# A change to a kernel

A Trainium2 kernel in raw Bass. Each change is traced through the code before it is run; then its result is given, and at the end why.

## The inputs

From the reference program:

~~~python
D_MODEL = 1024
BATCH = 1
SEQ = 256
DEPTH = 2
DEC_BATCH = 8
DEC_SEQ = 8
PAST_LEN = 1024
PAGE_SIZE = 128
N_A_LAYERS = DEPTH // 2
N_B_LAYERS = DEPTH - N_A_LAYERS
POOL_WINDOWS = (2, 4, 8, 16)
N_POOL_GROUPS = len(POOL_WINDOWS)
POOL_GROUP_DIM = D_MODEL // N_POOL_GROUPS
POOL_STATE = max(POOL_WINDOWS) - 1
N_HEADS = 16
HEAD_DIM = D_MODEL // N_HEADS
N_KV_HEADS = 4
HEADS_PER_KV = N_HEADS // N_KV_HEADS
CMP_BLOCK = 32
CMP_STRIDE = 16
CMP_HIDDEN = 2 * HEAD_DIM
SEL_BLOCK = 64
N_SEL = 16
WINDOW = 512
Q_BLOCK = 128
SEL_Q_BLOCK = 64
N_PAGED_SLOTS = 4
ROPE_THETA = 10000.0
SCALE = HEAD_DIM ** -0.5
N_GROUPS = 4
EXPERTS_PER_GROUP = 4
N_EXPERTS = N_GROUPS * EXPERTS_PER_GROUP
D_EXPERT = 512
TOP_K_INNER = 2
EPS = 1e-6
NEG = -1e30
TINY = 1e-30
BIG = 1e4
kernel_name = 'yoco_pool_nsa_hmoe_step'
~~~

The reference program's inputs, by name, type and shape:

~~~text
x_prompt: float32 [1, 256, 1024]
x_sample: float32 [8, 8, 1024]
state_pool: float32 [1, 8, 15, 1024]
cache_kv: float32 [80, 128, 4, 4, 64]
page_table: int32 [8, 8]
state_win: float32 [8, 512, 2, 4, 64]
norm_mix: float32 [2, 1024]
norm_ffn: float32 [2, 1024]
pool_w: float32 [1, 4, 256, 256]
pool_scale: float32 [1, 1024]
kv_norm: float32 [1024]
w_kv: float32 [1024, 1536]
k_norm: float32 [3, 64]
cmp_pe: float32 [2, 32, 64]
cmp_w1: float32 [2, 2048, 128]
cmp_b1: float32 [2, 128]
cmp_w2: float32 [2, 128, 64]
w_qg: float32 [1, 1024, 1072]
q_norm: float32 [1, 64]
w_o: float32 [1, 1024, 1024]
router_group: float32 [2, 1024, 4]
router_expert: float32 [2, 1024, 16]
w_gate_up: float32 [2, 16, 1024, 1024]
w_down: float32 [2, 16, 512, 1024]
~~~

## The kernel

This version passes the check below. Parts that the changes do not touch are left out, as marked.

~~~python
from contextlib import ExitStack, contextmanager
import concourse.bass as bass
from concourse import mybir
F32 = mybir.dt.float32
F32R = mybir.dt.float32r
I32 = mybir.dt.int32
ALU = mybir.AluOpType
ACT = mybir.ActivationFunctionType
AX = mybir.AxisListType
P = 128
D = 1024
KD = D // P
SEQ, NSEQ, STEPS = 256, 8, 8
NEWTOK = NSEQ * STEPS
TOK = SEQ + NEWTOK
TILE_ROWS = (P, P, NEWTOK)
NT = len(TILE_ROWS)
PAST, PAGE = 1024, 128
NPAGE = PAST // PAGE
WIN = 512
# ... lines 21 to 24 left out
HD, NH, NKV = 64, 16, 4
# ... lines 26 to 31 left out
NSB = PAST // SELB + 1
NE, NG, EPG, FE = 16, 4, 4, 512
CAP = 64
# ... lines 35 to 38 left out
NCONST = {"C": 0, "CA": 0}
# ... lines 40 to 48 left out
ARENA = 45152
class Map:
    WKV, WQG = 0, 12288
# ... lines 52 to 54 left out
    QROPE = 31248
    XT2 = 35344
# ... lines 57 to 78 left out
    RAW = (25360, 40528)
    SEL = (19216, 34384)
    HIDB = 29456
    CV = HIDB + 2 * 256
    PC = CV + 2 * NKV * HD
    DIAG = PC + 2 * 64
    PT = DIAG + 2 * P
    PROW = (QBR + 512, PT + 14 * P)
    CHUNKS = 34384
    GIVEN = 44640
    WO = 33664
    PTC = HEADS
    PTP = PTC + 2 * NKV * P + NKV * HD
    PP = 25088
class Steps:
    def __init__(self, eng, sem, base=0):
        self.eng, self.sem, self.n, self.base = eng, sem, 0, base
    def add(self, ins):
        ins.then_inc(self.sem, 1)
        self.n += 1
        self.eng.wait_ge(self.sem, self.base + self.n)
def build(nc, I, O):
    with ExitStack() as ctx:
        def sb(name, shape, dtype=F32):
            return ctx.enter_context(nc.sbuf_tensor(name, shape, dtype))
        M = {}
        M["H"] = sb("residual", [P, NT, D])
        M["C"] = sb("constants", [P, NCONST["C"]])
        M["gT"] = sb("gainsT", [P, 5, KD])
        M["stat"] = sb("row_stats", [P, 64])
        M["gates"] = sb("gates", [P, NT, 3 * NH])
        M["pages"] = sb("page_ids", [1, NSEQ * NPAGE], I32)
        M["kgain"] = sb("compressed_key_gain", [P, 1])
        M["sems"] = []
# ... lines 113 to 118 stand in the diff
                pool_mixer(nc, I, O, M)
            ffn(nc, I, M, 0)
# ... lines 121 to 126 stand in the diff
        with weight_ring(nc, M, 1):
            ffn(nc, I, M, 1)
        store_result(nc, O, M)
@contextmanager
def region(nc, M, tag, words):
    with nc.sbuf_tensor("modelT_" + tag, [P, KD, TOK], F32) as XT, \
            nc.sbuf_tensor("arena_" + tag, [P, words], F32) as A:
        M["XT"], M["A"] = XT, A
        yield
        del M["XT"], M["A"]
def new_sem(nc, M, name):
    M["sems"].append(nc.alloc_semaphore(name))
    return M["sems"][-1]
def clear_sems(nc, M):
    nc.clear_and_free_semaphores(M["sems"])
    M["sems"] = []
    nc.all_engine_barrier()
def const(M, name, rows=P):
    table, at, w = CONST[name]
    return M[table][0:rows, at:at + w]
def row_sums(act, scratch, stat, src, summed, rooted, scaled):
    for i, rows in enumerate(TILE_ROWS):
        act.activation(scratch[0:rows, :], src[0:rows, i, :], ACT.Square,
                       accum_out=stat[0:rows, i:i + 1]).then_inc(summed, 1)
        act.wait_ge(summed, i + 1)
    act.wait_ge(scaled, 1)
    act.activation(stat[:, 8:8 + NT], stat[:, 4:4 + NT], ACT.Sqrt).then_inc(rooted, 1)
HIDDEN_FIRST = (2, 4, 6)
def pool_operands(M):
    A, at = M["A"], 6 * D
# ... lines 157 to 159 left out
    return A[:, 0:D], A[:, D:2 * D], A[:, 5 * D:6 * D], PM, PW
class Ahead:
    FREE = 10
    def __init__(self, nc, M):
        words = M["ring"][:, :, :, :].rearrange("p r a n -> p (r a n)")
        at = lambda unit, n: words[:, unit * 2 * D:unit * 2 * D + n]
        self.W1 = at(self.FREE + 4, 4096).rearrange("p (k h i n) -> p k h i n", k=2, h=2, i=8)
        self.RAW = [at(u, 4096).rearrange("p (g k n) -> p g k n", g=NPAGE, k=2) for u in (self.FREE + 2, self.FREE)]
# ... lines 168 to 189 stand in the diff
                    pe.wait_ge(self.copied, 2 * (s - 1) + kind + 1)
            n = NKV * NPAGE * (PAGE // CHUNK)
            at = M["ps"][6 + kind][:, 1 - half:1 - half + n].rearrange("p (g n c) -> p g n c", g=NKV, n=NPAGE)
            for i in range(4 * part, 4 * part + 4):
                rhs = self.RAW[s % 2][:, :, kind, i * 32:(i + 1) * 32].rearrange("p n (g c) -> p g n c", g=NKV)
# ... lines 195 to 198 left out
    def copy(self, nc, act, M, m, stage):
        act.wait_ge(self.hidden, m + 1)
        nc.scalar.copy(stage, M["ps"][6 + m % 2][:, 1:257]).then_inc(self.copied, 1)
    def store(self, sp, M, s, stage):
        sp.wait_ge(self.copied, 2 * s + 2)
        sp.dma_start(M["hidden_first"][s], stage).then_inc(self.stored, 16)
def pool_mixer(nc, I, O, M):
    A, H, XT, ps, ahead = M["A"], M["H"], M["XT"], M["ps"], M["ahead"]
    gain, pscale, SP, PM, PW = pool_operands(M)
    XN = A[:, 2 * D:5 * D].rearrange("p (i n) -> p i n", i=NT)
    at = 6 * D + NPOOL * NPM + NPOOL * 2 * GD
    scratch = A[:, at:at + D]
    prod = A[:, at + D:at + 2 * D]
    stat = M["stat"]
    S = STATE * NSEQ
    with ExitStack() as ctx:
        sem = lambda n: new_sem(nc, M, n)
        x_in = [sem(f"x_landed{i}") for i in range(NT)]
        gain_in, scale_in, mats_in, weights_in, consts_in = (sem("pool_gain_landed"), sem("pool_scale_landed"),
                                                             sem("pool_mats_landed"), sem("pool_weights_landed"),
                                                             sem("constants_landed"))
        cleared, summed, scaled, rooted = sem("stats_cleared"), sem("pool_summed"), sem("pool_scaled"), sem("pool_rooted")
        chain, xn_ready = sem("pool_chain"), sem("pool_xn_ready")
        mixed, mix_copied = sem("pool_mixed"), sem("pool_mix_copied")
        projected, added, stored = sem("pool_projected"), sem("pool_added"), sem("pool_stored")
        block = ctx.enter_context(nc.Block())
        @block.sync
        def _(sp):
            sp.dma_start(M["pages"][:, :], I["page_ids"]).then_inc(ahead.pages_in, 16)
            for i, rows in enumerate(TILE_ROWS):
                src = I["x_prompt"][0, i * P:(i + 1) * P, :] if i < 2 else \
                    I["x_sample"].rearrange("b t d -> (b t) d")
                sp.dma_start(H[0:rows, i, :], src).then_inc(x_in[i], 16)
# ... lines 232 to 238 stand in the diff
            sp.dma_start(PW, I["pool_w"][0].rearrange("g (k p) n -> p g k n", p=P)).then_inc(weights_in, 16)
# ... lines 240 to 248 stand in the diff
            sp.dma_start(O["new_pool_prompt"][0, 0], XN[P - STATE:P, 1, :]).then_inc(stored, 16)
# ... lines 250 to 259 stand in the diff
                act.wait_ge(x_in[i], 16)
                act.activation(scratch[0:rows, :], H[0:rows, i, :], ACT.Square, accum_out=stat[0:rows, i:i + 1]).then_inc(summed, 1)
                act.wait_ge(summed, n + 1)
            act.wait_ge(scaled, 1)
            act.activation(stat[:, 8:8 + NT], stat[:, 4:4 + NT], ACT.Sqrt).then_inc(rooted, 1)
            for c in range(KD):
                act.wait_ge(mixed, c + 1)
                nc.scalar.copy(XT[:, c, :], ps[c % 2][:, 0:TOK]).then_inc(mix_copied, 1)
        @block.vector
        def _(dve):
            st = Steps(dve, chain)
            V = nc.vector
            V.memset(stat[:, :], 1.0).then_inc(cleared, 1)
# ... lines 273 to 276 left out
            dve.wait_ge(summed, 2)
# ... lines 278 to 294 left out
        def _(pe):
# ... lines 296 to 309 left out
            pe.wait_ge(weights_in, 16)
            pe.wait_ge(mix_copied, KD)
            for i, rows in enumerate(TILE_ROWS):
                for half in range(2):
# ... lines 314 to 316 left out
                    for g in (2 * half, 2 * half + 1):
                        for k in range(2):
                            last = pe.matmul(ps[2 + n % 4][0:rows, (g % 2) * GD:(g % 2 + 1) * GD],
                                             XT[:, 2 * g + k, i * P:i * P + rows], PW[:, g, k, :],
                                             start=(k == 0), stop=(k == 1))
                    last.then_inc(projected, 1)
            ahead.hide(nc, pe, M, 6, 8)
def row_rstd(nc, dve, st, stat, summed, scaled, rooted, width):
    dve.wait_ge(summed, NT)
    nc.vector.tensor_scalar(stat[:, 4:4 + NT], stat[:, 0:NT], 1.0 / width, EPS, ALU.mult, ALU.add)\
# ... lines 327 to 380 stand in the diff
PAIRS = NE // 2
UNITS = KD + NF
RING = 16
EARLY = 5
BATCH = 8
NBATCH = NE // BATCH
BP = BATCH // 2
@contextmanager
def weight_ring(nc, M, layer):
    with nc.sbuf_tensor(f"weight_ring{layer}", [P, RING, 2, D], F32) as M["ring"]:
        M["unit_in"] = [new_sem(nc, M, f"ffn{layer}_unit_landed{n}") for n in range(RING)]
        M["unit_used"] = new_sem(nc, M, f"ffn{layer}_unit_used")
        yield
        del M["ring"]
def load_unit(sp, I, M, layer, n):
    pair, j = divmod(n, UNITS)
    if j < KD:
        e, at, src = 2 * pair + j // 4, 2 * P * (j % 4), I["w_gate_up"]
    else:
        e, at, src = 2 * pair + j % 2, 2 * P * ((j - KD) // 2), I["w_down"]
    sp.dma_start(M["ring"][:, n % RING], src[layer][e, at:at + 2 * P, :].rearrange("(a p) n -> p a n", p=P))\
        .then_inc(M["unit_in"][n % RING], 16)
def ffn(nc, I, M, layer):
    with ExitStack() as ctx:
        def sb(name, shape, dtype=F32):
            return ctx.enter_context(nc.sbuf_tensor(f"ffn{layer}_{name}", shape, dtype))
        R = {
            "comb": sb("weights", [P, NT, NE]), "comb_over": sb("weights_over", [P, NT, NE]),
            "combp": sb("weight_parts", [P, NT, NE, 2], F32R), "member": sb("member", [P, NT, NE]),
            "rank": sb("rank", [P, NT, NE]), "list": sb("over_list", [1, 3 * NE]),
            "over": sb("over_ids", [1, MAXOVER + 1], I32),
            "xp": sb("x_parts", [P, 2, NT, D], F32R),
            "route": sb("route", [P, ROUTE]), "total": sb("expert_totals", [1, NE]),
        }
        with region(nc, M, f"f{layer}", 5376):
            ffn_front(nc, I, M, R, layer)
        moe(nc, I, M, R, layer)
        moe_over(nc, I, M, R, layer)
def ffn_front(nc, I, M, R, layer):
    H, XT, ps, stat, XP = M["H"], M["XT"], M["ps"], M["stat"], R["xp"]
    XN = M["A"][:, 0:NT * D].rearrange("p (i n) -> p i n", i=NT)
    scratch, square, gain = XN[:, 0, :], XN[:, 1, :], M["A"][:, 3 * D:4 * D]
    WR = M["A"][:, 4 * D:4 * D + KD * (NG + NE)].rearrange("p (k n) -> p k n", k=KD)
    STAGE = M["A"][:, 4352:4352 + 1024].rearrange("p (s k n) -> p s k n", s=2, k=2)
    ident, first, ahead = const(M, "ident"), const(M, "first"), M["ahead"]
    T = router_tables(R)
    with ExitStack() as ctx:
        sem = lambda n: new_sem(nc, M, f"front{layer}_" + n)
        gain_in, w_in, summed, scaled, rooted, chain = (sem("gain_landed"), sem("router_weights_landed"), sem("summed"),
                                                        sem("scaled"), sem("rooted"), sem("chain"))
        xn_ready, high, turned, by_dve, by_act = (sem("xn_ready"), sem("high_ready"), sem("turned"),
# ... lines 432 to 434 left out
        block = ctx.enter_context(nc.Block())
        @block.sync
        def _(sp):
            sp.dma_start(gain, I["norm_ffn"][layer:layer + 1, :].broadcast_to([P, D])).then_inc(gain_in, 16)
            for cols, name in ((slice(0, NG), "router_group"), (slice(NG, NG + NE), "router_expert")):
                sp.dma_start(WR[:, :, cols], I[name][layer].rearrange("(k p) n -> p k n", p=P)).then_inc(w_in, 16)
            if layer:
                for n in range(EARLY):
# ... lines 443 to 449 stand in the diff
            sp.dma_start(M["spill"], XT[:, :, :].rearrange("p k t -> p (k t)")).then_inc(spilled, 16)
            if layer == 0:
                ahead.store(sp, M, 1, STAGE[:, 1].rearrange("p k n -> p (k n)"))
                load_unit(sp, I, M, layer, ahead.FREE + 1)
                sp.wait_ge(ahead.stored, 32)
            sp.wait_ge(spilled, 16)
        @block.scalar
        def _(act):
            def square_rows(n, i):
                rows = TILE_ROWS[i]
                act.activation(scratch[0:rows], H[0:rows, i, :], ACT.Square, accum_out=stat[0:rows, i:i + 1]).then_inc(summed, 1)
                act.wait_ge(summed, n + 1)
            def copy_high(i):
                rows = TILE_ROWS[i]
                act.wait_ge(xn_ready, i + 1)
                nc.scalar.copy(XP[0:rows, 0, i, :], XN[0:rows, i, :]).then_inc(high, 1)
# ... lines 466 to 486 left out
        def _(pool):
            for i, rows in enumerate(TILE_ROWS[:-1]):
                pool.wait_ge(high, i + 1)
                nc.gpsimd.tensor_tensor(XP[0:rows, 1, i, :], XN[0:rows, i, :], XP[0:rows, 0, i, :].bitcast(F32), ALU.subtract)
# ... lines 491 to 550 left out
            V.tensor_tensor(WR, WR, M["gT"][:, (1, 4)[layer], :].unsqueeze(2).broadcast_to([P, KD, NG + NE]), ALU.mult)\
# ... lines 552 to 611 left out
    at, T = [0], {}
# ... lines 613 to 629 left out
def router_weights(nc, dve, M, R, exp_in, exp_out, ready, chain):
    V, T = nc.vector, router_tables(R)
    st = Steps(dve, chain)
# ... lines 633 to 670 left out
def reach(eng, sem, value):
    if value > 0:
        eng.wait_ge(sem, value)
def moe(nc, I, M, R, layer):
    H, ps, XP, RW = M["H"], M["ps"], R["xp"], M["ring"]
    ident, slots = const(M, "ident"), const(M, "slots")
    unit_in, used, early_hidden = M["unit_in"], M["unit_used"], M["ahead"]
    FH = FE // 2
    NM = 2 * NT
    with ExitStack() as ctx:
        def sb(name, shape, dtype=F32):
            return ctx.enter_context(nc.sbuf_tensor(f"moe{layer}_{name}", shape, dtype))
        SG = sb("gather", [P, NT, BATCH * CAP], F32R)
        XS = sb("gatheredT", [P, KD, BATCH * CAP])
        SIL, HR = sb("silu", [P, 2, FH]), sb("hidden", [P, 2, FH])
        HT = sb("hiddenT", [P, 2, 2, P])
        ST = sb("scatter", [P, TOK], F32R)
        YP = sb("down_parts", [P, 2, 2, FE], F32R)
        WS = sb("slot_weight", [P, 2])
        sem = lambda n: new_sem(nc, M, f"moe{layer}_{n}")
# ... lines 691 to 695 left out
        block = ctx.enter_context(nc.Block())
# ... lines 697 to 705 left out
        def _(sp):
            if layer == 0:
                sp.wait_ge(early_hidden.hidden, 6)
                for n in range(early_hidden.FREE + 2, RING):
                    load_unit(sp, I, M, layer, n)
                early_hidden.store(sp, M, 2, early_hidden.last.rearrange("p k n -> p (k n)"))
                sp.wait_ge(early_hidden.stored, 48)
                load_unit(sp, I, M, layer, early_hidden.FREE)
# ... lines 714 to 719 stand in the diff
                n = KD * b + c
                if c == 0:
                    pe.wait_ge(sg, b + 1)
# ... lines 723 to 824 left out
        def _(act):
            A = nc.scalar
# ... lines 827 to 853 left out
            T = router_tables(R)
# ... lines 855 to 871 left out
        def _(dve):
# ... lines 873 to 915 left out
            add_sums(PAIRS - 1, 0, NM)
            dve.wait_ge(added, NM * PAIRS)
def moe_over(nc, I, M, R, layer):
    H, ps, comb, stat, gT, gi = M["H"], M["ps"], R["comb_over"], M["stat"], M["gT"], (1, 4)[layer]
    with ExitStack() as ctx:
# ... lines 921 to 926 stand in the diff
        XT, SIL, HDN = part(at, KD, TOK), part(at + KD * TOK, NF, TOK), part(at + (KD + NF) * TOK, NF, TOK)
        sem = lambda n: new_sem(nc, M, f"over{layer}_{n}")
# ... lines 929 to 931 left out
        DG, ident = part(at + (KD + 2 * NF) * TOK, NT, P), const(M, "ident")
        diag, wide, normed = sem("scales_on_diagonal"), sem("scales_spread"), sem("x_normed")
        block = ctx.enter_context(nc.Block())
        def over_list(eng, body, before=None):
# ... lines 936 to 944 left out
        def _(sp):
            def load_x():
                sp.dma_start(XT[:, :, :].rearrange("p k t -> p (k t)"), M["spill"]).then_inc(x_in, 16)
            def load(k, e):
                sp.wait_ge(turn, k + 1)
                sp.dma_start(GU[:, :, :], I["w_gate_up"][layer][bass.ds(e, 1)].rearrange("a (k p) n -> p (a k) n", p=P))\
                    .then_inc(w_in, 16)
                sp.dma_start(DN[:, :, :], I["w_down"][layer][bass.ds(e, 1)].rearrange("a (k p) n -> p (a k) n", p=P))\
                    .then_inc(w_in, 16)
            over_list(sp, load, load_x)
# ... lines 955 to 981 left out
        def _(act):
            def expert(k, e):
                for f in range(NF):
                    act.wait_ge(pair, k * NF + (f + 1))
                    act.activation(SIL[:, f, :], ps[2 * f][:, 0:TOK], ACT.Silu).then_inc(silu, 1)
            over_list(act, expert)
# ... lines 988 to 1014 left out
def store_result(nc, O, M):
    with ExitStack() as ctx:
        stored = new_sem(nc, M, "y_stored")
        block = ctx.enter_context(nc.Block())
        @block.sync
        def _(sp):
            for i, rows in enumerate(TILE_ROWS):
                dst = O["y_prompt"][0, i * P:(i + 1) * P, :] if i < 2 else O["y_sample"].rearrange("b t d -> (b t) d")
                sp.dma_start(dst, M["H"][0:rows, i, :]).then_inc(stored, 16)
            sp.wait_ge(stored, 16 * NT)
def view(M, at, *dims):
    n = 1
    for d in dims:
        n *= d
    names = "abcd"[:len(dims)]
    v = M["A"][:, at:at + n]
    if len(dims) == 1:
# ... lines 1032 to 1056 stand in the diff
    GAIN, SQ = view(M, Map.GAIN24, 24, HD), view(M, Map.SQ, 24, HD)
    t1, t2 = view(M, Map.ROT, 24, HD // 2), view(M, Map.ROT + 24 * HD // 2, 24, HD // 2)
    gates = M["gates"]
# ... lines 1060 to 1066 stand in the diff
    def place(i, m):
        n = i * NC + m
        return (ps[n % 8], slice(0, P)) if i < NT - 1 else (ps[4 + m // 2], slice(m % 2 * NEWTOK, m % 2 * NEWTOK + NEWTOK))
# ... lines 1070 to 1076 left out
    ident, stepsel, seqsel = const(M, "ident"), const(M, "stepsel", NEWTOK), const(M, "seqsel", NEWTOK)
    def query_pair(which, i, j, h):
        rows = TILE_ROWS[i]
        src, at = ((HEADS, 8), (QR, 0))[which]
# ... lines 1081 to 1083 left out
        rows = TILE_ROWS[i]
# ... lines 1085 to 1088 left out
        for which in range(2):
# ... lines 1090 to 1093 left out
    for which in range(2):
# ... lines 1095 to 1097 left out
    NB = len(batches)
    LATE = 10
    with ExitStack() as ctx:
        sem = lambda n: new_sem(nc, M, "proj_" + n)
        weights_in, gains_in = M["weights_in"], sem("gains_landed")
        product, copied, parts = sem("product_ready"), sem("product_copied"), sem("part_copied")
        squared, scaled, rooted = sem("squares_ready"), sem("mean_ready"), sem("root_ready")
# ... lines 1105 to 1113 stand in the diff
            sp.dma_start(O["new_win_sample"][:, 0:WIN - STEPS], I["state_win"][:, STEPS:WIN]).then_inc(stored, 16)
            W1 = view(M, Map.W1, 2, 2, 8, HID)
            CR = view(M, Map.CHUNKS, 2, 8 * NKV, 2, HD)
            for i in range(NT):
                if i == 2:
                    sp.wait_ge(turned, 1)
# ... lines 1120 to 1128 left out
                else:
# ... lines 1130 to 1135 left out
                    sp.wait_ge(copied, NT * NC)
                    sp.dma_start(O["new_kv_sample"].rearrange("b t s g d -> (b t) (s g d)"),
                                 KV[0:NEWTOK, i, :]).then_inc(stored, 16)
                    for b in range(NSEQ):
                        sp.dma_start(O["new_win_sample"][b, WIN - STEPS:WIN].rearrange("t s g d -> t (s g d)"),
# ... lines 1141 to 1150 stand in the diff
                        pe.wait_ge(copied, n - 7)
                    bank, _ = place(i, c)
                    for k in range(KD):
                        last = pe.matmul(bank[:, 0:w], T[:, k, i * P:(i + 1) * P], W[:, k, at:at + w],
                                         start=(k == 0), stop=(k == KD - 1))
                    last.then_inc(product, 1)
            pe.wait_ge(copied, 8)
            for m in range(0, NC, 2):
                for k in range(KD):
                    for x in range(2):
                        T, W, at, w = chunks[orders[NT - 1][m + x]]
# ... lines 1162 to 1165 left out
            for n, (srcs, w, dst) in enumerate(batches):
                if n == 0:
                    pe.wait_ge(copied, 2 * NC)
# ... lines 1169 to 1179 left out
            pe.wait_ge(copied, NT * NC)
# ... lines 1181 to 1189 left out
        def _(act):
            def square_heads(i, rows, flat):
                act.wait_ge(copied, i * NC + heads_from[i])
                act.wait_ge(parts, 2 * (i + 1))
                if i:
                    act.wait_ge(scaled, i)
                act.activation(SQ[0:rows].rearrange("p h d -> p (h d)"), flat, ACT.Square).then_inc(squared, 1)
# ... lines 1197 to 1202 stand in the diff
                         [(flat[:, KW:2 * KW], 0), (WN[0:rows, i, KW:2 * KW], KW)],
                         [(HEADS[0:rows, i, 8:16].rearrange("p (h g) d -> p g h d", g=2), 0)],
                         [(HEADS[0:rows, i, 16:24].rearrange("p (h g) d -> p g h d", g=2), 0)],
                         [(gates[0:rows, i, :], 0)]]
                for m, c in enumerate(orders[i]):
# ... lines 1208 to 1211 left out
                    for last, (dst, at) in zip((len(dests[c]) == 1, True), dests[c]):
# ... lines 1213 to 1216 left out
                        act.activation(dst, src, ACT.Copy, scale=stat[r, 12 + i:13 + i]).then_inc(copied if last else parts, 1)
                if heads_from[i] == NC:
                    square_heads(i, rows, flat)
            act.wait_ge(copied, NT * NC)
            act.activation(gates[:, :, :], gates[:, :, :], ACT.Sigmoid).then_inc(parts, 1)
            for n in list(range(LATE)) + list(range(LATE + 1, len(batches), 2)):
                act.wait_ge(turned, n + 1)
                copy_batch(n, True).then_inc(by_act, 1)
        @block.vector
# ... lines 1226 to 1232 stand in the diff
                st.add(V.tensor_reduce(stat[r, 16:40], SQ[r], AX.X, ALU.add))
                V.tensor_scalar(stat[r, 40:64], stat[r, 16:40], 1.0 / HD, EPS, ALU.mult, ALU.add).then_inc(scaled, 1)
                dve.wait_ge(rooted, i + 1)
                st.add(V.reciprocal(stat[r, 40:64], stat[r, 16:40]))
                x = HEADS[r, i]
                st.add(V.tensor_tensor(x, x, stat[r, 40:64].unsqueeze(2).broadcast_to([rows, 24, HD]), ALU.mult))
# ... lines 1239 to 1267 left out
        def _(pool):
            pool.wait_ge(turned, 1)
            nc.gpsimd.memset(view(M, Map.QBN, 4 * 2 * P), 0.0)
            nc.gpsimd.memset(view(M, Map.W2, 2 * 3 * HD), 0.0)
            nc.gpsimd.memset(view(M, Map.CVP, NKV * 3 * HD), 0.0)
            nc.gpsimd.memset(view(M, Map.VP, 2 * 2 * NKV * 3 * HD), 0.0).then_inc(zeroed, 1)
            pool.wait_ge(zeroed, 1)
            for i in range(2):
                nc.gpsimd.tensor_copy(VP[:, i, 0, :, HD:2 * HD], KV4[:, i, 3].rearrange("p (g d) -> p g d", g=NKV))
                nc.gpsimd.tensor_copy(VP[:, i, 1, :, HD:2 * HD], WN2[:, i, 1].rearrange("p (g d) -> p g d", g=NKV))
def page_id(sp, I, M, b, pg, name):
    return sp.value_load(M["pages"][0:1, bass.ds(b * NPAGE + pg, 1)], min_val=0, max_val=I[name].shape[0] - 1)
HIDDEN_HERE = tuple(b for b in range(NSEQ) if b not in HIDDEN_FIRST)
def load_raw_pages(sp, I, M, b, s):
    RAW = view(M, Map.RAW[s], NPAGE, 2 * 256)
    for pg in range(NPAGE):
        which = page_id(sp, I, M, b, pg, "pages_raw")
        sp.dma_start(RAW[:, pg], I["pages_raw"][bass.ds(which, 1)].rearrange("a p n -> p (a n)")).then_inc(M["raw_in"][s], 16)
def load_sequence(sp, I, M, b, s):
    W, S = view(M, Map.SEL[s] + NPAGE * 512, 4 * WIN), view(M, Map.SEL[s], NPAGE, 512)
# ... lines 1288 to 1291 left out
    for pg in range(NPAGE):
        which = page_id(sp, I, M, b, pg, "pages_sel")
# ... lines 1294 to 1296 left out
        half = slice(par * HD, (par + 1) * HD)
# ... lines 1298 to 1301 left out
def samples(nc, I, O, M):
    ps, OT = M["ps"], M["XT"]
# ... lines 1304 to 1309 left out
    RAW = [view(M, at, NPAGE, 2, 256) for at in Map.RAW]
    HIDB, GIVEN = view(M, Map.HIDB, 2, 256), view(M, Map.GIVEN, 2, 256)
    NB = NCS + 1
# ... lines 1313 to 1318 left out
    SEL = [view(M, at, NPAGE, 512) for at in Map.SEL]
# ... lines 1320 to 1323 left out
    PR, PT, DG = [view(M, at, NCOL) for at in Map.PROW], view(M, Map.PT, 14, P), view(M, Map.DIAG, 2, P)
# ... lines 1325 to 1330 left out
    ident, blockones, headsum, iota = const(M, "ident"), const(M, "blockones"), const(M, "headsum"), const(M, "iota")
# ... lines 1332 to 1336 left out
    with ExitStack() as ctx:
        sem = lambda n: new_sem(nc, M, "smp_" + n)
        w_in, rows_in, small_in = M["cmp_weights_in"], M["cmp_rows_in"], sem("small_landed")
        rturned, rcopied, placed, rhidden, biased = (sem("rows_turned"), sem("rows_copied"), sem("position_placed"),
                                                     sem("rows_hidden_ready"), sem("bias_ready"))
# ... lines 1342 to 1344 left out
        raw_in, sequence_in, given_in = M["raw_in"], M["sequence_in"], sem("given_landed")
        hidden, gelu, ck, cv, cv_out = (sem("hidden_ready"), sem("gelu_ready"), sem("ck_ready"), sem("cv_ready"),
                                        sem("cv_copied"))
        squared, ss, mean, root, ckt = (sem("ck_squared"), sem("ck_summed"), sem("mean_ready"), sem("root_ready"),
# ... lines 1349 to 1354 left out
        scaled, turned, copied, summed, own = (sem("scales_ready"), sem("probs_turned"), sem("turned_copied"),
# ... lines 1356 to 1360 left out
        oturned, out, chain, cleared = sem("out_turned"), sem("out_copied"), sem("chain"), sem("mask_ends_cleared")
        block = ctx.enter_context(nc.Block())
        ROUNDS = range(NSEQ + 2)
        @block.sync
        def _(sp):
            sp.dma_start(W2[:, :, HD:2 * HD], I["cmp_w2"].rearrange("k p n -> p k n")).then_inc(small_in, 16)
            sp.dma_start(PEC, I["cmp_pe"]).then_inc(small_in, 16)
            sp.dma_start(B1, I["cmp_b1T"]).then_inc(small_in, 16)
            sp.dma_start(KG[:, :], I["k_gainT"]).then_inc(small_in, 16)
            def load_given(sp, s):
                if s:
                    sp.wait_ge(gelu, 2 * HIDDEN_FIRST[s - 1] + 2)
                sp.dma_start(GIVEN.rearrange("p k n -> p (k n)"), M["hidden_first"][s]).then_inc(given_in, 16)
            sp.wait_ge(M["rows_stored"], 16 * (4 + NSEQ))
            load_raw_pages(sp, I, M, 0, 0)
            load_sequence(sp, I, M, 0, 0)
            sp.wait_ge(rturned, 2)
            load_raw_pages(sp, I, M, 1, 1)
            load_sequence(sp, I, M, 1, 1)
            load_given(sp, 0)
            for i in range(2, NSEQ):
                if i < len(HIDDEN_HERE):
                    sp.wait_ge(hidden, 2 * i - 2)
                    load_raw_pages(sp, I, M, HIDDEN_HERE[i], i % 2)
                sp.wait_ge(summed, i - 1)
                load_sequence(sp, I, M, i, i % 2)
                if i in HIDDEN_FIRST[:-1]:
                    load_given(sp, HIDDEN_FIRST.index(i) + 1)
        @block.gpsimd
        def _(pool):
            for b in range(NSEQ):
                if b >= 2:
                    pool.wait_ge(cscore, b - 1)
                queries_of(nc, QSN, QBN, b, b % 2, qbn)
                if b >= 2:
                    pool.wait_ge(score, 4 * (b - 1))
                queries_of(nc, QSR, QBR, b, b % 2, qbr)
            pool.wait_ge(qbr, 4 * NSEQ)
            pool.wait_ge(hidden, 2 * len(HIDDEN_HERE))
            nc.gpsimd.memset(PCM[:, :, :, NCP:], 0.0).then_inc(padded, 1)
        @block.tensor
        def _(pe):
            def turn_rows():
                pe.wait_ge(rows_in, 64)
                for kind in range(2):
                    for i in range(8):
                        for g in range(NKV):
                            last = pe.transpose(ps[kind][:, (i * NKV + g) * NCH:(i * NKV + g + 1) * NCH],
                                                CR[0:NCH, kind, i * NKV + g].rearrange("c r d -> c (r d)"),
                                                ident[0:NCH, 0:NCH])
                    last.then_inc(rturned, 1)
# ... lines 1412 to 1628 left out
        def _(act):
            A = nc.scalar
# ... lines 1631 to 1662 left out
            def softmax(b):
                s = b % 2
                act.wait_ge(negmax, b + 1)
                for n, dst, src, br in ((5, slice(WCOL, NCOL), ps[2][:, 0:WIN], 1),
# ... lines 1667 to 1669 left out
                    act.activation(PR[s][:, dst], src, ACT.Exp, bias=sm[:, s, br:br + 1], scale=SCALE,
                                   accum_out=sm[:, s, n:n + 1]).then_inc(expd, 1)
# ... lines 1672 to 1869 left out
def attend_prompt(nc, I, M):
    ps, OT, H, gates = M["ps"], M["XT"], M["H"], M["gates"]
# ... lines 1872 to 1877 left out
    DG = view(M, Map.PP + 8 * SEQ + 4 * NH * CHUNK + 128, 1, 4, P)
    sm = view(M, Map.SMALL, 2, 16)
    causal = const(M, "causal").rearrange("p (t k) -> p t k", t=2)
    ident = const(M, "ident")
    WO = view(M, Map.WO, KD, D)
# ... lines 1883 to 1891 left out
        sem = lambda n: new_sem(nc, M, "attp_" + n)
        score, masked, negmax, expd, scaled = (sem("scores_ready"), sem("scores_masked"), sem("negmax_ready"),
                                               sem("exp_ready"), sem("scales_ready"))
        turned, copied, summed, out, chain = (sem("probs_turned"), sem("turned_copied"), sem("values_summed"),
                                              sem("out_copied"), sem("chain"))
        product, shifted, added = sem("out_product_ready"), sem("out_product_shifted"), sem("out_product_added")
        block = ctx.enter_context(nc.Block())
        @block.sync
        def _(sp):
            sp.dma_start(WO, I["w_o"][0].rearrange("(k p) n -> p k n", p=P)).then_inc(wo_in, 16)
# ... lines 1902 to 2053 left out
            def add(src, tile, rows, half):
                hv = H[0:rows, tile, half * 512:(half + 1) * 512]
                V.tensor_tensor(hv, src, hv, ALU.add).then_inc(added, 1)
# ... lines 2057 to 2083 left out
        table, at, w = CONST[name]
# ... lines 2085 to 2109 left out
    half = HD // 2
# ... lines 2111 to 2154 left out
    pages = x["cache_kv"]
# ... lines 2156 to 2166 left out
    feed, I, O = {}, {}, {}
# ... lines 2168 to 2170 left out
        I[name] = nc.dram_tensor(f"in_{name}", a.shape, mybir.dt.from_np(a.dtype), kind="ExternalInput").ap()
# ... lines 2172 to 2176 left out
~~~

## The check

Each version is built for the chip and then run in the instruction-level simulator with its race detector on. The run must end, and the outputs must be finite and agree with the reference within bounds. A version can fail by a data race, a semaphore race, a deadlock, NaN or inf, wrong values, a read of memory that it has not written, or a refusal by the build. The simulator fills memory that was never written with NaN and refuses most reads of bytes that still belong to an earlier tile. The race detector takes semaphore waits and drains, with what follows from them, as order. Queue order serves between TensorE's matmuls and transposes, except in the row-tile case below; on another engine it does not order a compute instruction's write after an earlier compute instruction's read, whatever the distance. It also counts as data races, when nothing orders them, two engines on one PSUM bank and 32-partition quadrant, reads included; two matmuls from different row tiles of one tiling mode into one bank and quadrant; and two Pool instructions in which different Q7 cores both read or both write the same 16 partitions, the cores being counted from each operand's start partition. A wait on an engine's compute instruction covers its earlier compute instructions. Most reads of SBUF or PSUM bytes last written under another tensor's name are refused, padding included.

## Change 1, to the kernel above

~~~diff
--- before.py
+++ after.py
@@ -113,6 +113,7 @@
         M["ps"] = [ctx.enter_context(nc.psum_tensor(f"bank{i}", [P, 512], F32)) for i in range(8)]
         M["spill"] = nc.dram_tensor("ffn_input_T", [P, KD * TOK], F32, kind="Internal").ap()
         M["hidden_first"] = nc.dram_tensor("hidden_first", [len(HIDDEN_FIRST), P, 512], F32, kind="Internal").ap()
+        M["kv_in"] = [nc.alloc_semaphore(f"key_value_weights_landed{c}") for c in range(3)]
         with weight_ring(nc, M, 0):
             M["ahead"] = Ahead(nc, M)
             with region(nc, M, "a", 12800):
@@ -121,6 +122,7 @@
         clear_sems(nc, M)
         with region(nc, M, "b", ARENA), nc.sbuf_tensor("attention_constants", [P, NCONST["CA"]], F32) as CA:
             M["CA"] = CA
+            M["sems"] += M["kv_in"]
             M["wo_in"] = new_sem(nc, M, "w_o_landed")
             stage_attention(nc, I, O, M)
         clear_sems(nc, M)
@@ -168,22 +170,25 @@
         self.last = at(self.FREE, 512).rearrange("p (k n) -> p k n", k=2)
         self.pages_in = new_sem(nc, M, "page_ids_landed")
         self.w_in = [new_sem(nc, M, f"ahead_weights_landed{k}") for k in range(2)]
-        self.raw_in = [new_sem(nc, M, f"ahead_pages_landed{s}") for s in range(2)]
+        self.raw_in = [new_sem(nc, M, f"ahead_pages_landed{s}") for s in range(len(HIDDEN_FIRST))]
+        self.odd_in = new_sem(nc, M, "ahead_odd_pages_landed")
         self.hidden, self.copied = new_sem(nc, M, "ahead_hidden_ready"), new_sem(nc, M, "ahead_hidden_copied")
         self.stored = new_sem(nc, M, "ahead_hidden_stored")
     def load_weights(self, sp, I, kind):
         sp.dma_start(self.W1[:, kind].rearrange("p h i n -> p (h i n)"), I["cmp_w1_rows"][kind]).then_inc(self.w_in[kind], 16)
-    def load_pages(self, sp, I, M, s):
-        for pg in range(NPAGE):
-            which = page_id(sp, I, M, HIDDEN_FIRST[s], pg, "pages_raw")
-            sp.dma_start(self.RAW[s % 2][:, pg], I["pages_raw"][bass.ds(which, 1)].rearrange("a p n -> p (a n)"))\
-                .then_inc(self.raw_in[s % 2], 16)
+    def load_pages(self, eng, I, M, s, pages, landed):
+        for pg in pages:
+            which = page_id(eng, I, M, HIDDEN_FIRST[s], pg, "pages_raw")
+            eng.dma_start(self.RAW[s % 2][:, pg], I["pages_raw"][bass.ds(which, 1)].rearrange("a p n -> p (a n)"))\
+                .then_inc(landed, 16)
     def hide(self, nc, pe, M, lo, hi):
         for q in range(lo, hi):
             s, kind, half, part = q // 8, q // 4 % 2, q // 2 % 2, q % 2
             if q % 4 == 0:
                 if kind == 0:
-                    pe.wait_ge(self.raw_in[s % 2], 16 * NPAGE * (s // 2 + 1))
+                    pe.wait_ge(self.raw_in[s], 16 * (NPAGE if s else NPAGE // 2))
+                    if s == 0:
+                        pe.wait_ge(self.odd_in, 16 * (NPAGE // 2))
                 if s == 0:
                     pe.wait_ge(self.w_in[kind], 16)
                 else:
@@ -232,7 +237,7 @@
             ahead.load_weights(sp, I, 0)
             sp.dma_start(gain, I["norm_mix"][0:1, :].broadcast_to([P, D])).then_inc(gain_in, 16)
             sp.wait_ge(ahead.pages_in, 16)
-            ahead.load_pages(sp, I, M, 0)
+            ahead.load_pages(sp, I, M, 0, range(0, NPAGE, 2), ahead.raw_in[0])
             sp.dma_start(PM, I["pool_mats"]).then_inc(mats_in, 16)
             sp.dma_start(SP[0:S, :], I["state_pool"][0].rearrange("b r d -> (b r) d")).then_inc(mats_in, 16)
             ahead.load_weights(sp, I, 1)
@@ -240,9 +245,7 @@
             sp.dma_start(pscale, I["pool_scale"][0:1, :].broadcast_to([P, D])).then_inc(scale_in, 16)
             sp.dma_start(M["C"][:, :], I["consts"]).then_inc(consts_in, 16)
             sp.dma_start(M["gT"][:, :, :], I["gainsT"]).then_inc(consts_in, 16)
-            ahead.load_pages(sp, I, M, 1)
-            for n in range(ahead.FREE):
-                load_unit(sp, I, M, 0, n)
+            ahead.load_pages(sp, I, M, 1, range(NPAGE), ahead.raw_in[1])
             sp.dma_start(O["new_pool_sample"][0, :, 0:STATE - STEPS, :],
                          I["state_pool"][0, :, STEPS:STATE, :]).then_inc(stored, 16)
             sp.wait_ge(xn_ready, NT)
@@ -250,10 +253,14 @@
             for b in range(NSEQ):
                 sp.dma_start(O["new_pool_sample"][0, b, STATE - STEPS:STATE, :],
                              XN[b * STEPS:(b + 1) * STEPS, 2, :]).then_inc(stored, 16)
+            for n in range(ahead.FREE):
+                load_unit(sp, I, M, 0, n)
             sp.wait_ge(stored, 16 * (2 + NSEQ))
             sp.wait_ge(consts_in, 32)
         @block.scalar
         def _(act):
+            act.wait_ge(ahead.pages_in, 16)
+            ahead.load_pages(act, I, M, 0, range(1, NPAGE, 2), ahead.odd_in)
             act.wait_ge(cleared, 1)
             for n, i in enumerate((0, 2)):
                 rows = TILE_ROWS[i]
@@ -327,54 +334,6 @@
         .then_inc(scaled, 1)
     dve.wait_ge(rooted, 1)
     st.add(nc.vector.reciprocal(stat[:, 12:12 + NT], stat[:, 8:8 + NT]))
-def norm_transpose(nc, I, M, tag, targets):
-    H, ps, stat, gT = M["H"], M["ps"], M["stat"], M["gT"]
-    scratch = M["A"][:, 31248:31248 + D]
-    ident = const(M, "ident")
-    with ExitStack() as ctx:
-        sem = lambda n: new_sem(nc, M, tag + n)
-        summed, scaled, rooted, chain = sem("_summed"), sem("_scaled"), sem("_rooted"), sem("_chain")
-        turned, copied = sem("_turned"), sem("_copied")
-        consts_in = sem("_constants_landed")
-        block = ctx.enter_context(nc.Block())
-        @block.sync
-        def _(sp):
-            sp.dma_start(M["CA"][:, :], I["attention_consts"]).then_inc(consts_in, 16)
-            load_projections(sp, I, M)
-            sp.wait_ge(consts_in, 16)
-        @block.scalar
-        def _(act):
-            row_sums(act, scratch, stat, H, summed, rooted, scaled)
-        @block.vector
-        def _(dve):
-            st = Steps(dve, chain)
-            n = 0
-            for i, rows in enumerate(TILE_ROWS):
-                for half in range(2):
-                    dve.wait_ge(turned, n + 1)
-                    for gi, T in targets:
-                        last = nc.vector.tensor_tensor(
-                            T[:, 4 * half:4 * half + 4, i * P:i * P + rows],
-                            ps[n % 4][:, 0:4 * rows].rearrange("p (k t) -> p k t", k=4),
-                            gT[:, gi, 4 * half:4 * half + 4].unsqueeze(2).broadcast_to([P, 4, rows]), ALU.mult)
-                    last.then_inc(copied, 1)
-                    n += 1
-            row_rstd(nc, dve, st, stat, summed, scaled, rooted, D)
-            st.add(nc.vector.tensor_copy(stat[NEWTOK:P, 14:15], stat[0:NEWTOK, 14:15]))
-            dve.wait_ge(copied, n)
-        @block.tensor
-        def _(pe):
-            n = 0
-            for i, rows in enumerate(TILE_ROWS):
-                for half in range(2):
-                    if n >= 4:
-                        pe.wait_ge(copied, n - 3)
-                    for k in range(4):
-                        c = 4 * half + k
-                        last = pe.transpose(ps[n % 4][:, k * rows:(k + 1) * rows],
-                                            H[0:rows, i, c * P:(c + 1) * P], ident[0:rows, 0:rows])
-                    last.then_inc(turned, 1)
-                    n += 1
 MAXOVER = min(NE, 2 * TOK // (CAP + 1))
 NF = FE // P
 ROUTE = 420
@@ -443,7 +402,7 @@
                     load_unit(sp, I, M, layer, n)
             else:
                 sp.wait_ge(ahead.hidden, 2)
-                ahead.load_pages(sp, I, M, 2)
+                ahead.load_pages(sp, I, M, 2, range(NPAGE), ahead.raw_in[2])
                 ahead.store(sp, M, 0, STAGE[:, 0].rearrange("p k n -> p (k n)"))
             sp.wait_ge(by_dve, NT)
             sp.wait_ge(by_act, NT)
@@ -714,6 +673,13 @@
             for n in range(EARLY if layer else RING, UNITS * PAIRS):
                 reach(sp, used, n - RING + 1)
                 load_unit(sp, I, M, layer, n)
+            if layer == 0:
+                words = RW[:, :, :, :].rearrange("p r a n -> p (r a n)")
+                for c in range(3):
+                    at = KD * TOK + Map.WKV + c * 4096
+                    sp.wait_ge(used, UNITS * (PAIRS - 1) + max(0, (at + 4095) // (2 * D) - 3))
+                    sp.dma_start(words[:, at:at + 4096].rearrange("p (k n) -> p k n", k=KD),
+                                 I["w_kv"].rearrange("(k p) n -> p k n", p=P)[:, :, c * 512:(c + 1) * 512]).then_inc(M["kv_in"][c], 16)
         @block.tensor
         def _(pe):
             def gather(b, c):
@@ -921,6 +887,7 @@
         words = M["ring"][:, :, :, :].rearrange("p r a n -> p (r a n)")
         def part(at, *dims):
             n = dims[0] * dims[1]
+            at += KD * TOK + Map.WQG
             return words[:, at:at + n].rearrange("p (k n) -> p k n", k=dims[0])
         GU, DN = part(0, KD, 2 * FE), part(KD * 2 * FE, NF, D)
         at = KD * 2 * FE + NF * D
@@ -1032,25 +999,18 @@
         return v
     return v.rearrange(f"p ({' '.join(names)}) -> p {' '.join(names)}", **dict(zip(names, dims)))
 def stage_attention(nc, I, O, M):
-    M["weights_in"] = [new_sem(nc, M, f"projection_weights_landed{c}") for c in range(5)]
+    M["weights_in"] = M["kv_in"] + [new_sem(nc, M, f"projection_weights_landed{c}") for c in range(2)]
     M["rows_stored"] = new_sem(nc, M, "projection_rows_stored")
     M["cmp_weights_in"], M["cmp_rows_in"] = new_sem(nc, M, "compression_weights_landed"), new_sem(nc, M, "chunk_rows_landed")
     M["raw_in"] = [new_sem(nc, M, f"raw_pages_landed{s}") for s in range(2)]
     M["sequence_in"] = [new_sem(nc, M, f"sequence_landed{s}") for s in range(2)]
-    norm_transpose(nc, I, M, "mix1", [(2, M["XT"]), (3, view(M, Map.XT2, KD, TOK))])
     project(nc, I, O, M)
     samples(nc, I, O, M)
     attend_prompt(nc, I, M)
-def load_projections(sp, I, M):
-    WKV, WQG = view(M, Map.WKV, KD, 6 * NKV * HD), view(M, Map.WQG, KD, NH * HD + 3 * NH)
-    for W, name, width in ((WKV, I["w_kv"], 6 * NKV * HD), (WQG, I["w_qg"][0], NH * HD + 3 * NH)):
-        for at in range(0, width - width % 512, 512):
-            end = at + 512 if width - at - 512 >= 512 else width
-            sp.dma_start(W[:, :, at:end], name.rearrange("(k p) n -> p k n", p=P)[:, :, at:end])\
-                .then_inc(M["weights_in"][at // 512 + (3 if W is WQG else 0)], 16)
 def project(nc, I, O, M):
     XT, XT2, ps, stat = M["XT"], view(M, Map.XT2, KD, TOK), M["ps"], M["stat"]
-    WKV, WQG = view(M, Map.WKV, KD, 6 * NKV * HD), view(M, Map.WQG, KD, NH * HD + 3 * NH)
+    WKV, WQG = view(M, Map.WKV, 3, KD, 2 * NKV * HD), view(M, Map.WQG, KD, NH * HD + 3 * NH)
+    H, gT, scratch = M["H"], M["gT"], view(M, Map.QROPE, D)
     HEADS = view(M, Map.HEADS, NT, 24, HD)
     KV, WN = view(M, Map.KVROWS, NT, 4 * NKV * HD), view(M, Map.WINROWS, NT, 2 * NKV * HD)
     QR = view(M, Map.QROPE, NT, NH, HD)
@@ -1060,7 +1020,7 @@
     cos = const(M, "cos").rearrange("p (i d) -> p i d", i=NT)
     sin = const(M, "sin").rearrange("p (i d) -> p i d", i=NT)
     KW = NKV * HD
-    chunks = [(XT2, WKV, 0, 512), (XT2, WKV, 512, 512), (XT2, WKV, 1024, 512),
+    chunks = [(XT2, WKV[:, 0], 0, 512), (XT2, WKV[:, 1], 0, 512), (XT2, WKV[:, 2], 0, 512),
               (XT, WQG, 0, 512), (XT, WQG, 512, 512), (XT, WQG, 1024, 3 * NH)]
     NC = len(chunks)
     orders = [range(NC)] * (NT - 1) + [(1, 2, 3, 4, 0, 5)]
@@ -1105,9 +1065,16 @@
         chain, roped, kv_stored, stored = sem("chain"), sem("rows_roped"), sem("prompt_rows_stored"), M["rows_stored"]
         turned, by_dve, by_act = sem("batch_turned"), sem("batch_copied_by_dve"), sem("batch_copied_by_act")
         zeroed, gl, gsum = sem("zeroed"), sem("gate_rows_spread"), sem("gates_summed")
+        summed, mean, root, scale_in = sem("row_squares_summed"), sem("row_means"), sem("row_roots"), sem("row_scales_ready")
+        x_turned, kv_copied, q_copied, consts_in = (sem("rows_turned"), sem("rows_copied_for_keys"),
+                                                    sem("rows_copied_for_queries"), sem("attention_constants_landed"))
         block = ctx.enter_context(nc.Block())
         @block.sync
         def _(sp):
+            for c, (at, end) in enumerate(((0, 512), (512, NH * HD + 3 * NH))):
+                sp.dma_start(WQG[:, :, at:end], I["w_qg"][0].rearrange("(k p) n -> p k n", p=P)[:, :, at:end])\
+                    .then_inc(weights_in[3 + c], 16)
+            sp.dma_start(M["CA"][:, :], I["attention_consts"]).then_inc(consts_in, 16)
             for lo, hi, src in ((0, 4, I["k_norm"][1:2, :]), (4, 8, I["k_norm"][2:3, :]), (8, 24, I["q_norm"][0:1, :])):
                 sp.dma_start(GAIN[:, lo:hi, :], src.unsqueeze(1).broadcast_to([1, hi - lo, HD])
                              .broadcast_to([P, hi - lo, HD])).then_inc(gains_in, 16)
@@ -1141,10 +1108,31 @@
                                      WN[b * STEPS:(b + 1) * STEPS, i, :]).then_inc(stored, 16)
         @block.tensor
         def _(pe):
+            def turn_rows(i):
+                rows = TILE_ROWS[i]
+                for half in range(2):
+                    m = 2 * i + half
+                    if m >= 4:
+                        pe.wait_ge(kv_copied, m - 3)
+                        pe.wait_ge(q_copied, m - 3)
+                    for k in range(4):
+                        c = 4 * half + k
+                        last = pe.transpose(ps[4 + m % 4][:, k * rows:(k + 1) * rows],
+                                            H[0:rows, i, c * P:(c + 1) * P], ident[0:rows, 0:rows])
+                    last.then_inc(x_turned, 1)
+            turn_rows(0)
+            turn_rows(1)
             for i in range(NT - 1):
                 for c in orders[i]:
                     T, W, at, w = chunks[c]
                     n = i * NC + c
+                    if n == 1:
+                        turn_rows(2)
+                    if c == 0:
+                        pe.wait_ge(kv_copied, 2 * i + 2)
+                    if i == 0 and c == 3:
+                        pe.wait_ge(kv_copied, 2 * NT)
+                        pe.wait_ge(q_copied, 2 * NT)
                     if i == 0 and c < NC - 1:
                         pe.wait_ge(weights_in[c], 16)
                     if n >= 8:
@@ -1197,6 +1185,12 @@
                 act.wait_ge(scaled, i + 1)
                 act.activation(stat[0:rows, 16:40], stat[0:rows, 40:64], ACT.Sqrt).then_inc(rooted, 1)
             for i, rows in enumerate(TILE_ROWS):
+                act.activation(scratch[0:rows, :], H[0:rows, i, :], ACT.Square, accum_out=stat[0:rows, i:i + 1]).then_inc(summed, 1)
+                act.wait_ge(summed, i + 1)
+            act.wait_ge(mean, 1)
+            act.activation(stat[:, 8:8 + NT], stat[:, 4:4 + NT], ACT.Sqrt).then_inc(root, 1)
+            act.wait_ge(scale_in, 1)
+            for i, rows in enumerate(TILE_ROWS):
                 flat = HEADS[0:rows, i].rearrange("p h d -> p (h d)")
                 dests = [[(KV[0:rows, i, 0:512], 0)],
                          [(flat[:, 0:KW], 0), (KV[0:rows, i, 3 * KW:4 * KW], KW)],
@@ -1226,7 +1220,24 @@
         def _(dve):
             V = nc.vector
             st = Steps(dve, chain)
+            def copy_rows(m, T, gi, done):
+                i, half = divmod(m, 2)
+                rows = TILE_ROWS[i]
+                dve.wait_ge(x_turned, m + 1)
+                V.tensor_tensor(T[:, 4 * half:4 * half + 4, i * P:i * P + rows],
+                                ps[4 + m % 4][:, 0:4 * rows].rearrange("p (k t) -> p k t", k=4),
+                                gT[:, gi, 4 * half:4 * half + 4].unsqueeze(2).broadcast_to([P, 4, rows]), ALU.mult).then_inc(done, 1)
+            for m in range(4):
+                copy_rows(m, XT2, 3, kv_copied)
+            row_rstd(nc, dve, st, stat, summed, mean, root, D)
+            V.tensor_copy(stat[NEWTOK:P, 14:15], stat[0:NEWTOK, 14:15]).then_inc(scale_in, 1)
+            for m in range(4):
+                copy_rows(m, XT, 2, q_copied)
+            for m in range(4, 2 * NT):
+                copy_rows(m, XT2, 3, kv_copied)
+                copy_rows(m, XT, 2, q_copied)
             dve.wait_ge(gains_in, 48)
+            dve.wait_ge(consts_in, 16)
             for i, rows in enumerate(TILE_ROWS):
                 r = slice(0, rows)
                 dve.wait_ge(squared, i + 1)
~~~

### Trace

**Step 1. The hunks, in order.**
- `build`: three semaphores `kv_in` are allocated outside `M["sems"]`.
- `build`: `kv_in` joins `M["sems"]` only in region "b".
- `Ahead`: `raw_in` grows to three, `odd_in` is new, `load_pages` takes engine, pages and semaphore, and `hide` gets new waits.
- `pool_mixer` sync: even pages of s=0 go to `raw_in[0]`.
- `pool_mixer` sync: s=1 goes to `raw_in[1]`, and the ten `load_unit` calls leave this place.
- `pool_mixer`: those calls follow the output stores; ScalarE loads the odd pages on `odd_in`.
- `norm_transpose` is removed.
- `ffn_front`: s=2 goes to `raw_in[2]`.
- `moe`, layer 0: three DMAs write `w_kv` into ring words and increment `kv_in`.
- `moe_over`: `part` shifts by `KD * TOK + Map.WQG`.
- `stage_attention`: `weights_in` begins with `kv_in`; `load_projections` is removed.
- `project`: `WKV` becomes [3, KD, 512], `chunks` follows, and new semaphores are added.
- `project` sync: `WQG` and `CA` loads.
- `project` TensorE: `turn_rows` into banks 4 to 7, with new waits.
- `project` ScalarE: row squares and root.
- `project` VectorE: `copy_rows`, `row_rstd`, and a wait on `consts_in`.

**Step 2. Page loads.** For s=0, pages 0, 2, 4, 6 give `raw_in[0]` = 64 and pages 1, 3, 5, 7 give `odd_in` = 64. At q=0 `hide` waits for 16·4 = 64 on each. For s=1 and s=2 it waits for 128 from eight DMAs on a semaphore of their own. Can a partial count meet a wait? The Trainium skill, "DMA: Bandwidth & Descriptors", warns that DMAs sharing a semaphore can fill an intermediate count early. Every wait here is the full total. ScalarE reads `M["pages"]` only after `act.wait_ge(ahead.pages_in, 16)`, and ScalarE may issue a plain DMA. The s=2 load over `RAW[0]` still follows `sp.wait_ge(ahead.hidden, 2)`.

**Step 3. Moved unit loads.** Units 0 to 9 now follow `sp.wait_ge(xn_ready, NT)`. They fill slots 0 to 9, while `RAW` and `W1` start at slot 10. Their consumers are in `moe`, so `xn_ready` cannot depend on them and no cycle forms.

**Step 4. Prefetch in `moe`.** `UNITS` = 12 and `PAIRS` = 8 give 96 units. A slot is 2048 words, and the last unit of slot s is 80+s. The existing `reach(sp, used, n - RING + 1)` shows that unit u is free once `used` reaches u+1.
- c=0: words 2560 to 6655, slots 1 to 3. The last unit is 83, and the wait is 84+0 = 84.
- c=1: words 6656 to 10751, slots 3 to 5. The last unit is 85, and the wait is 84+2 = 86.
- c=2: words 10752 to 14847, slots 5 to 7. The last unit is 87, and the wait is 84+4 = 88.

Each wait is exactly what is needed. The increments of `used` are in left-out lines. The destination `words` is a view of `RW = M["ring"]`, the tensor `weight_ring0`.

**Step 5. `moe_over`.** The shift is 2560 + 12288 = 14848, the first word past the prefetch. The parts take 8192 (`GU`) + 4096 (`DN`) + 2560 (`XT`) + 1280 + 1280 (`SIL`, `HDN`) + 384 (`DG`) = 17792 words. They end at 32640, and the ring holds 16·2048 = 32768 words. The parts fit with 128 words spare and do not touch the bytes in flight.

**Step 6. Life of `kv_in`.** Does the first `clear_sems` clear a semaphore that a DMA may still increment? It clears `M["sems"]`, which does not hold `kv_in` until `M["sems"] += M["kv_in"]`. The second clear comes after TensorE has waited for 16 on each of the three. Both clears stay away from the increments.

**Step 7. What left with `norm_transpose`.** The wait on `consts_in`, the final `dve.wait_ge(copied, n)`, the block boundary and `load_projections` are gone. The constants wait returns as `dve.wait_ge(consts_in, 16)` before the rope loop. The uses of `stepsel` and `seqsel` are left out. `WQG` is loaded again under `weights_in[3]` and `weights_in[4]`, with columns 512 to 1072 covering chunks 4 and 5. No DMA writes the view `WKV` any more.

**Step 8. PSUM in `project`.** Transposes m=0..3 fill banks 4 to 7, and VectorE reads each after `x_turned` ≥ m+1. Product n=0 writes bank 0 after `kv_copied` ≥ 2. At n=1, m=4 and m=5 overwrite banks 4 and 5 after both counters reach 1 and 2. At n=3 TensorE waits for 6 on both counters, so products n=4..7 find banks 4 to 7 released and `XT` complete. Tile 1 waits for `kv_copied` ≥ 4, and tile 2 is covered by the waits for 6. Only VectorE reads banks 4 to 7 in this window, and ScalarE reads banks 0 to 3. Each `tensor_tensor` has one PSUM input, which is legal.

**Step 9. Cycles and `stat`.** `q_copied` needs `row_rstd`, which needs `summed` and `root` from ScalarE. Those need `H` and `mean`, and `mean` follows VectorE's `copy_rows` for m=0..3, which need only TensorE's `turn_rows(0)` and `turn_rows(1)`; these wait for nothing, so no cycle forms. `Steps.add` orders the reciprocal before the `tensor_copy` of column 14. `act.wait_ge(scale_in, 1)` precedes the scaled copies that read `stat[r, 12 + i:13 + i]`. `scratch` lies at `Map.QROPE`; its three writes are chained by `summed`, and VectorE waits for `summed` ≥ 3 before it reaches the rope loop. This part is ordered throughout.

**Step 10. Who writes `WKV`?** `view` slices `M["A"]`, which in region "b" is the tensor `arena_b`. `WKV` covers its words 0 to 12287. The first read is the matmul at i=0, c=0, k=0, with `W[:, k, at:at + w]` taken from `WKV[:, 0]`.

If `modelT_b` starts where the ring started, its 2560 words put `arena_b` word 0 at ring word 2560, which matches `at` for c=0. The layout [KD, 512] per chunk also matches, and `pe.wait_ge(weights_in[c], 16)` orders the read after the landing.

The last writer of those bytes, however, is the DMA into `weight_ring0`, a tensor freed at the end of `with weight_ring(nc, M, 0)`. Before the change, `load_projections` wrote them through `view(M, Map.WKV, ...)`, under `arena_b`. No printed line writes them under that name now before that read. The check refuses most reads of bytes last written under another tensor's name. If the addresses did not coincide, `arena_b` would still never have written these words, so the class of fault is the same.

**Step 11. Weighing.** The page totals, the bounds in `moe_over` and the bank handovers close on printed lines; the ring waits rest on left-out increments of `used`. The read in step 10 fails on every schedule, and it comes at the first product of `project`. A race in left-out lines of `moe` would come earlier, but the printed counts give no sign of one. The forecast is a refused read of `WKV`, whose bytes still belong to `weight_ring0`.

Verdict before the run: it reads memory that it has not written, or goes out of bounds (chance of passing: 7 in 100).

### Result

The version read memory that it had not written, or went out of bounds.

~~~text
RuntimeError: Attempt to read data for sbuf tensor arena_b (id: 37) accessed memory that's potentially conflicting with
  - weight_ring0 (line 349, 
~~~

## Why change 1 failed

Another version passed the same check. Against the failing version (the hunks that bear on the fault; 5 others are left out):

~~~diff
--- before.py
+++ after.py
@@ -109,6 +111,7 @@
         M["gates"] = sb("gates", [P, NT, 3 * NH])
         M["pages"] = sb("page_ids", [1, NSEQ * NPAGE], I32)
         M["kgain"] = sb("compressed_key_gain", [P, 1])
+        M["arena"] = sb("arena", [P, KD * TOK + Map.UPPER])
         M["sems"] = []
         M["ps"] = [ctx.enter_context(nc.psum_tensor(f"bank{i}", [P, 512], F32)) for i in range(8)]
         M["spill"] = nc.dram_tensor("ffn_input_T", [P, KD * TOK], F32, kind="Internal").ap()
@@ -116,11 +119,11 @@
         M["kv_in"] = [nc.alloc_semaphore(f"key_value_weights_landed{c}") for c in range(3)]
         with weight_ring(nc, M, 0):
             M["ahead"] = Ahead(nc, M)
-            with region(nc, M, "a", 12800):
+            with region(nc, M, "a", RING * 2 * D, 11776):
                 pool_mixer(nc, I, O, M)
             ffn(nc, I, M, 0)
         clear_sems(nc, M)
-        with region(nc, M, "b", ARENA), nc.sbuf_tensor("attention_constants", [P, NCONST["CA"]], F32) as CA:
+        with region(nc, M, "b", 0, ARENA - Map.UPPER), nc.sbuf_tensor("attention_constants", [P, NCONST["CA"]], F32) as CA:
             M["CA"] = CA
             M["sems"] += M["kv_in"]
             M["wo_in"] = new_sem(nc, M, "w_o_landed")
@@ -130,12 +133,15 @@
             ffn(nc, I, M, 1)
         store_result(nc, O, M)
 @contextmanager
-def region(nc, M, tag, words):
-    with nc.sbuf_tensor("modelT_" + tag, [P, KD, TOK], F32) as XT, \
-            nc.sbuf_tensor("arena_" + tag, [P, words], F32) as A:
-        M["XT"], M["A"] = XT, A
+def region(nc, M, tag, at, words):
+    M["XT"] = piece(M, at, P, KD, TOK)
+    with nc.sbuf_tensor("upper_" + tag, [P, words], F32) as M["A"]:
         yield
-        del M["XT"], M["A"]
+    del M["XT"], M["A"]
+def piece(M, at, *dims):
+    v = M["arena"][0:dims[0], at:at + math.prod(dims[1:])]
+    names = "abc"[:len(dims) - 1]
+    return v.rearrange(f"p ({' '.join(names)}) -> p {' '.join(names)}", **dict(zip(names, dims[1:])))
 def new_sem(nc, M, name):
     M["sems"].append(nc.alloc_semaphore(name))
     return M["sems"][-1]
@@ -346,11 +351,11 @@
 BP = BATCH // 2
 @contextmanager
 def weight_ring(nc, M, layer):
-    with nc.sbuf_tensor(f"weight_ring{layer}", [P, RING, 2, D], F32) as M["ring"]:
-        M["unit_in"] = [new_sem(nc, M, f"ffn{layer}_unit_landed{n}") for n in range(RING)]
-        M["unit_used"] = new_sem(nc, M, f"ffn{layer}_unit_used")
-        yield
-        del M["ring"]
+    M["ring"] = piece(M, 0, P, RING, 2, D)
+    M["unit_in"] = [new_sem(nc, M, f"ffn{layer}_unit_landed{n}") for n in range(RING)]
+    M["unit_used"] = new_sem(nc, M, f"ffn{layer}_unit_used")
+    yield
+    del M["ring"]
 def load_unit(sp, I, M, layer, n):
     pair, j = divmod(n, UNITS)
     if j < KD:
@@ -994,7 +999,11 @@
     for d in dims:
         n *= d
     names = "abcd"[:len(dims)]
-    v = M["A"][:, at:at + n]
+    if at < Map.UPPER:
+        assert at + n <= Map.UPPER
+        v = M["arena"][:, KD * TOK + at:KD * TOK + at + n]
+    else:
+        v = M["A"][:, at - Map.UPPER:at - Map.UPPER + n]
     if len(dims) == 1:
         return v
     return v.rearrange(f"p ({' '.join(names)}) -> p {' '.join(names)}", **dict(zip(names, dims)))
~~~

The fault is a read of `arena_b` bytes last written under `weight_ring0`. The new lines in `moe` send `w_kv` into `words`, a view of `RW = M["ring"]`, at `at = KD * TOK + Map.WKV + c * 4096`, words 2560 to 14847. The ring is freed, `region` allocates `arena_b`, and `project` reads `view(M, Map.WKV, 3, KD, 2 * NKV * HD)` from it. In the passing kernel `load_projections` wrote those words through `arena_b`; the change removed it. The check's rule decides: most reads of bytes last written under another tensor's name are refused, this one included. The message names both tensors but no instruction; the reader is likely the first product matmul.

The repair allocates one tensor, `M["arena"]`, makes the ring `piece(M, 0, P, RING, 2, D)`, and lets `view` slice `M["arena"][:, KD * TOK + at:...]`. Write and read then share name and offset, 2560 for c=0. That cures the fault, since the bytes are read under the name they were written under and the handover no longer depends on where two allocations land.

On a chip (not run) the read is ordered by `pe.wait_ge(weights_in[c], 16)` and would likely find the right bytes if `modelT_b` starts where the ring did. The message shows overlap, not that exact offset.

The trace in hindsight. Step 10 decided it: it found that the last writer of `WKV` is the DMA into `weight_ring0` and that no printed line writes those words under `arena_b` before the read. Step 4 rested on left-out increments of `used`, steps 7 and 9 on left-out uses of `stepsel`, `seqsel` and the rope loop, and step 10 took it only as a condition that `modelT_b` starts where the ring started. The message confirms that `arena_b` overlaps `weight_ring0`, not the exact offset. It also shows that nothing earlier, in `moe` or `moe_over`, stopped this run, which answers the doubt of step 11 for the simulator alone.

To carry over. When a load is moved ahead across the end of a `with nc.sbuf_tensor` scope, check that the DMA's destination and the later read are views of the same tensor, not two allocations expected to share an address.
